# A change to a kernel

A Trainium2 kernel in raw Bass. Each change is traced through the code before it is run; then its result is given, and at the end why.

## The inputs

From the reference program:

~~~python
D_MODEL = 1024
BATCH = 1
SEQ = 256
DEPTH = 1
DEC_BATCH = 1
DEC_SEQ = 512
PAST_LEN = 128
N_META = 16
EPS = 1e-6
D_FF = 2816
SSD_D_INNER = D_MODEL
SSD_HEADDIM = 64
SSD_HEADS = SSD_D_INNER // SSD_HEADDIM
SSD_GROUPS = 4
SSD_STATE = 128
SSD_CONV = 5
SSD_CHUNK = 128
SSD_GN = SSD_GROUPS * SSD_STATE
SSD_CONV_DIM = SSD_D_INNER + 2 * SSD_GN
HG_WIDTH = D_MODEL
HG_HEADDIM = 128
HG_HEADS = HG_WIDTH // HG_HEADDIM
HG_CHUNK = 64
IN_WIDTHS = (SSD_D_INNER, SSD_CONV_DIM, 2 * SSD_HEADS, HG_WIDTH, 2 * HG_WIDTH, HG_WIDTH, HG_WIDTH, 2 * D_MODEL)
IN_COLS = sum(IN_WIDTHS)
kernel_name = 'hybrid_ssd_hgrn2_bidir_encoder'
_drawn_inputs = setup_inputs
def setup_inputs(seed: int = 0) -> dict:
    key = jax.random.key(seed)
    ks = jax.random.split(key, 26)
    nrm = lambda k, shape, scale: jax.random.normal(k, shape, jnp.float32) * scale
    gain = lambda k, shape: 1.0 + 0.05 * jax.random.normal(k, shape, jnp.float32)
    dt0 = jnp.exp(jax.random.uniform(ks[0], (DEPTH, 2, SSD_HEADS), jnp.float32, np.log(1e-3), np.log(1e-1)))
    return {
        'x_prompt': nrm(ks[1], (BATCH, SEQ, D_MODEL), 1.0),
        'x_sample': nrm(ks[2], (DEC_BATCH, DEC_SEQ, D_MODEL), 1.0),
        'meta_tokens': nrm(ks[3], (N_META, D_MODEL), 1.0),
        'ffn1_norm': gain(ks[4], (DEPTH, D_MODEL)),
        'ffn1_w_gate_up': nrm(ks[5], (DEPTH, D_MODEL, 2 * D_FF), D_MODEL ** -0.5),
        'ffn1_w_down': nrm(ks[6], (DEPTH, D_FF, D_MODEL), D_FF ** -0.5),
        'mix_norm': gain(ks[7], (DEPTH, D_MODEL)),
        'w_in': nrm(ks[8], (DEPTH, D_MODEL, IN_COLS), D_MODEL ** -0.5),
        'ssd_conv_w': nrm(ks[9], (DEPTH, SSD_CONV, SSD_CONV_DIM), SSD_CONV ** -0.5),
        'ssd_conv_b': nrm(ks[10], (DEPTH, SSD_CONV_DIM), 0.02),
        'ssd_dt_bias': dt0 + jnp.log(-jnp.expm1(-dt0)),
        'ssd_a_log': jnp.log(jax.random.uniform(ks[11], (DEPTH, 2, SSD_HEADS), jnp.float32, 1.0, 16.0)),
        'ssd_d': gain(ks[12], (DEPTH, SSD_HEADS)),
        'ssd_norm': gain(ks[13], (DEPTH, SSD_D_INNER)),
        'ssd_w_proj': nrm(ks[14], (DEPTH, SSD_D_INNER, D_MODEL), SSD_D_INNER ** -0.5),
        'hg_lb_table': nrm(ks[15], (2, DEPTH + 1, HG_WIDTH), 0.1),
        'hg_norm': gain(ks[16], (DEPTH, HG_WIDTH)),
        'hg_w_proj': nrm(ks[17], (DEPTH, HG_WIDTH, D_MODEL), HG_WIDTH ** -0.5),
        'w_out': nrm(ks[18], (DEPTH, D_MODEL, D_MODEL), D_MODEL ** -0.5),
        'ffn2_norm': gain(ks[19], (DEPTH, D_MODEL)),
        'ffn2_w_gate_up': nrm(ks[20], (DEPTH, D_MODEL, 2 * D_FF), D_MODEL ** -0.5),
        'ffn2_w_down': nrm(ks[21], (DEPTH, D_FF, D_MODEL), D_FF ** -0.5),
        'final_norm': gain(ks[22], (D_MODEL,)),
    }
def setup_inputs(seed=0):
    import zlib
    import numpy as np
    out = dict(_drawn_inputs(seed))
    spreads = {}
    factors = {'ssd_conv_b': 3.891,
     'ssd_d': 5.606,
     'hg_lb_table': 8.0,
     'hg_norm': 4.17,
     'ffn2_norm': 3.323}
    for name, (base, spread) in spreads.items():
        noise = np.random.default_rng([zlib.crc32(name.encode()), seed]).standard_normal(out[name].shape)
        drawn = base * np.exp(spread * noise) if base else spread * noise
        out[name] = __import__('jax').numpy.asarray(drawn.astype(out[name].dtype))
    for name, factor in factors.items():
        out[name] = (out[name] * factor).astype(out[name].dtype)
    return out
~~~

## The kernel

This version passes the check below. Parts that the changes do not touch are left out, as marked.

~~~python
from contextlib import ExitStack
import concourse.bass as bass
from concourse import mybir
P = 128
F32 = mybir.dt.float32
F32R = mybir.dt.float32r
I32 = mybir.dt.int32
ALU = mybir.AluOpType
ACT = mybir.ActivationFunctionType
D = 1024
KT = D // P
D_FF = 2816
N_META, N_P, N_S = 16, 256, 512
NT = N_META + N_P + N_S
NX = N_P + N_S
HEADS, GROUPS, HPG, STATE, PD = 16, 4, 4, 128, 64
# ... lines 17 to 22 left out
Z0, X0, B0, C0, DT0 = 0, D, 2 * D, 2 * D + 512, 3 * D
HQ0 = DT0 + 2 * HEADS
HF0, HI0, HG0, GA0 = HQ0 + D, HQ0 + 3 * D, HQ0 + 4 * D, HQ0 + 5 * D
FF_GROUPS = [(0, 8), (8, 7), (15, 7)]
assert FF_GROUPS[-1][0] + FF_GROUPS[-1][1] == D_FF // P
CI = 2 + N_META + N_P + 2 + N_META + N_S + 2
CO = CI - (TAPS - 1)
CO_META = [0, N_META + N_P + 2]
NC = NX // P
CP = N_P // P
CO_CHUNK = [N_META + P * c + (0 if c < CP else 2 + N_META) for c in range(NC)]
META = NC
FFN_JOBS = sum(2 * n + KT for _, n in FF_GROUPS)
J_DT = FFN_JOBS
J_SSD = J_DT + 1
J_PA = J_SSD + 6 * GROUPS
J_HG = J_PA + 2 * KT
J_PB = J_HG + 5 * HH
# ... lines 41 to 46 stand in the diff
    return ((c0, SPLIT), (SPLIT, NT))
class Tally:
    def __init__(self, eng, sem):
        self.eng, self.sem, self.n, self.stride, self.i, self.start = eng, sem, 0, 0, None, 0
    def add(self, ins):
        ins.then_inc(self.sem, 1)
        self.n += 1
    def wait(self, back=0):
        self.eng.wait_ge(self.sem, lin(self.n - back, self.stride, self.i))
    def enter(self, i, stride):
        self.i, self.stride, self.start = i, stride, self.n
    def leave(self, trips):
        assert self.n - self.start == self.stride, (self.n - self.start, self.stride)
        self.n = self.start + self.stride * trips
        self.i, self.stride = None, 0
def build(nc, x_prompt, x_sample, meta_tokens, ffn1_norm, ffn1_w_gate_up, ffn1_w_down, mix_norm, w_in,
          ssd_conv_w, ssd_conv_b, ssd_dt_bias, ssd_a_log, ssd_d, ssd_norm, ssd_w_proj, hg_lb_table,
          hg_norm, hg_w_proj, w_out, ffn2_norm, ffn2_w_gate_up, ffn2_w_down, final_norm, y_prompt, y_sample):
    ctx = ExitStack()
    with ctx:
        def sb(name, shape, dt=F32, where=ctx):
            return where.enter_context(nc.sbuf_tensor(name, shape, dt))
        def sem(name):
            return ctx.enter_context(nc.semaphore(name))
        xh = sb("xh", [P, KT, NT], F32R)
        xl = sb("xl", [P, KT, NT], F32R)
        raw = [sb(f"raw{s}", [P, KT, P]) for s in range(2)]
        whi = [sb(f"whi{s}", [P, KT, P], F32R) for s in range(2)]
        wlo = [sb(f"wlo{s}", [P, KT, P], F32R) for s in range(2)]
# ... lines 76 to 103 left out
        norm_w = {n: vec_b[:, KT * k:KT * (k + 1)] for k, n in enumerate(["ffn1", "mix", "ssd", "hg", "ffn2", "final"])}
# ... lines 105 to 128 left out
        m_a = scope(lambda new: dict(lo=new("ya_lo", [P, KT, NX], F32R), _pad=new("pad_a", [P, KT * N_META]),
                                     hi=new("ya_hi", [P, KT, NX], F32R)))
        m_h = scope(lambda new: dict(
# ... lines 132 to 136 left out
            lo=new("hlo", [P, 2, 2]), nw=new("hnw", [P, 1]), turn=new("turn", [P, NC]),
# ... lines 138 to 140 left out
        m_b = scope(lambda new: dict(lo=new("yb_lo", [P, KT, NX], F32R), _pad=new("pad_b", [P, KT * N_META]),
                                     hi=new("yb_hi", [P, KT, NX], F32R), mh=new("mh", [P, KT, NX], F32R),
# ... lines 143 to 152 left out
        dif, osq = rs, acc[:, 0:NX]
        slot = [ctx.enter_context(nc.psum_tensor(f"slot{s}", [P, 2 * BANK], F32)) for s in range(2)]
        aux2 = [ctx.enter_context(nc.psum_tensor(f"aux{s}", [P, 2 * BANK], F32)) for s in range(2)]
        out_ps = slot + aux2
        aux = [aux2[b // 2][:, BANK * (b % 2):BANK * (b % 2 + 1)] for b in range(4)]
        h_spill = nc.dram_tensor("h_spill", (P, KT, NX), F32, kind="Internal").ap()
        m_spill = nc.dram_tensor("m_spill", (KT, P, NX), F32, kind="Internal").ap()
        vec_in = sem("vec_in")
        const_ok = sem("const_ok")
        vec_mm = sem("vec_mm")
        lb_sub, lb_exp, dec_ok = sem("lb_sub"), sem("lb_exp"), sem("dec_ok")
        vec_ok = sem("vec_ok")
        x_in = [sem(f"x_in{s}") for s in range(2)]
# ... lines 166 to 172 stand in the diff
        sq_ok, acc_ok = sem("sq_ok"), sem("acc_ok")
        norm_mm, rs_ln, rs_ok = sem("norm_mm"), sem("rs_ln"), sem("rs_ok")
        tmp_ok, xh_ok = sem("tmp_ok"), sem("xh_ok")
        xn_ok = [sem("xn_even"), sem("xn_odd")]
        spill_out, spill_in = sem("spill_out"), sem("spill_in")
        dve_step, act_step, pool_step = sem("dve_step"), sem("act_step"), sem("pool_step")
        dt_exp, dt_ok, dt_mm, dt_tok, dt_sum, dt_dec, dt_all = (
            sem(n) for n in ("dt_exp", "dt_ok", "dt_mm", "dt_tok", "dt_sum", "dt_dec", "dt_all"))
        z_ok, conv_ok, co_ok, tr_mm, tr_ok = (sem(n) for n in ("z_ok", "conv_ok", "co_ok", "tr_mm", "tr_ok"))
        gat_ok, xw_ok, up_mm, up_ok = sem("gat_ok"), sem("xw_ok"), sem("up_mm"), sem("up_ok")
        off_mm, off_ok, yoff_ok = sem("off_mm"), sem("off_ok"), sem("yoff_ok")
        rh_ok, rl_ok, seg_mm, exp_ok = sem("rh_ok"), sem("rl_ok"), sem("seg_mm"), sem("exp_ok")
        cb_mm, cbm_ok, wy_ok = sem("cb_mm"), sem("cbm_ok"), sem("wy_ok")
        xdt_ok, y_mm, yz_ok, ya_ok = sem("xdt_ok"), sem("y_mm"), sem("yz_ok"), sem("ya_ok")
        pa_hi, pa_lo = sem("pa_hi"), sem("pa_lo")
        pm_out, m_in = [sem("pm_out0"), sem("pm_out1")], [sem("m_in0"), sem("m_in1")]
        f_ok, ln_ok, bc_ok, d_ok, e_ok, k_ok, q_ok = (sem(n) for n in ("f_ok", "ln_ok", "bc_ok", "d_ok", "e_ok", "k_ok", "q_ok"))
        ht_mm, ht_ok, kv_mm, kv_ok, a_mm, am_ok, o_mm = (
            sem(n) for n in ("ht_mm", "ht_ok", "kv_mm", "kv_ok", "a_mm", "am_ok", "o_mm"))
        osq_ok, os_mm, ors_ln, ors_ok, yb_ok = (sem(n) for n in ("osq_ok", "os_mm", "ors_ln", "ors_ok", "yb_ok"))
        mg_ok, mh_ok, ml_ok = sem("mg_ok"), sem("mh_ok"), sem("ml_ok")
        out_mm, out_ok = sem("out_mm"), [sem("out_ok0"), sem("out_ok1")]
        out_done = [sem("out_done0"), sem("out_done1")]
# ... lines 196 to 200 left out
        def wait(eng, sem_, n, v, G):
            if G[1] is not None or v + n * G[0] > 0:
                eng.wait_ge(sem_, lin(v + n * G[0], n, G[1]))
        H_BANKS = [[(0, -1)], [(1, 3), (1, 11)], [(0, 0), (0, 4), (1, 2), (1, 10)], [(0, 1), (0, 5), (1, 1), (1, 9)],
                   [(0, 2), (0, 6), (1, 8)], [(0, 7), (1, 7)], [(0, 8), (1, 6)], [(0, 9), (1, 5)], [(0, 10)]]
        H_UPD = [v for b in H_BANKS for v in b]
        H_END = [sum(map(len, H_BANKS[:u + 1])) for u in range(len(H_BANKS))]
        X_TILES = [(meta_tokens, 0, N_META, 0)] + [(x_prompt[0], P * c, P, N_META + P * c) for c in range(CP)] + \
            [(x_sample[0], P * c, P, N_META + N_P + P * c) for c in range(NC - CP)]
        FFNS = [(0, f1, 0, ffn1_w_gate_up[0], ffn1_w_down[0]), (J_FF2, f2, N_META, ffn2_w_gate_up[0], ffn2_w_down[0])]
        def ffn_groups(j0):
            out = []
            for n, (f, k) in enumerate(FF_GROUPS):
# ... lines 214 to 225 stand in the diff
            rows = lambda v: v.rearrange("a (t p) -> (a t) p", p=P)
            for k in range(TAPS):
                sp.dma_start(f1["va"][16 * k:16 * (k + 1), :], ssd_conv_w[0, k].rearrange("(t p) -> t p", p=P)).then_inc(vec_in, 16)
            sp.dma_start(f1["va"][80:96, :], rows(ssd_conv_b)).then_inc(vec_in, 16)
            sp.dma_start(f1["va"][96:128, :], hg_lb_table.rearrange("d l (t p) -> (d l t) p", p=P)).then_inc(vec_in, 16)
            for k, v in enumerate((ffn1_norm, mix_norm, ssd_norm, hg_norm, ffn2_norm)):
                sp.dma_start(f1["vb"][KT * k:KT * (k + 1), :], rows(v)).then_inc(vec_in, 16)
            sp.dma_start(f1["vb"][5 * KT:6 * KT, :], final_norm.rearrange("(t p) -> t p", p=P)).then_inc(vec_in, 16)
            sp.dma_start(dtb[:, :], ssd_dt_bias.rearrange("a d h -> (d h) a")).then_inc(vec_in, 16)
            sp.dma_start(alog[:, :], ssd_a_log.rearrange("a d h -> (d h) a")).then_inc(vec_in, 16)
            sp.dma_start(drow[:, :], ssd_d.broadcast_to([P, HEADS])).then_inc(vec_in, 16)
            for n, (src, r, k, _) in enumerate(X_TILES):
                if n >= 2:
                    sp.wait_ge(x_mm, n - 1)
                sp.dma_start(f1["io"][n % 2][0:k, :], src[r:r + k, :]).then_inc(x_in[n % 2], 16)
                if n < 2:
                    load(FFNS[0][3][:, D_FF * n:D_FF * n + P], KT, n)
            def ffn(j0, _m, _c0, w_gu, w_down):
                for n, f, k, jg, jd in ffn_groups(j0):
                    first = 1 if jg == 0 else 0
                    with sp.Fori(first, k) as i:
                        load(w_gu[:, at(i, P, f * P)], KT, jg if jg >= 2 else 2, 2, i if jg >= 2 else i - 1)
                        load(w_gu[:, at(i, P, f * P + D_FF)], KT, jg + 1 if jg >= 2 else 3, 2, i if jg >= 2 else i - 1)
                    with sp.Fori(0, KT // 2) as i:
                        for c in range(2):
                            load(w_down[P * f:P * (f + k), at(i, 2 * P, c * P)], k, jd + c, 2, i)
# ... lines 252 to 265 stand in the diff
                        load(W[:, at(i, 2 * P, off + a * P)], KT, J_HG + 5 * a + c, 10, i)
            with sp.Fori(0, KT // 2) as i:
                for c in range(2):
                    load(W[:, at(i, 2 * P, GA0 + D + c * P)], KT, J_PB + c, 4, i)
                for c in range(2):
                    load(hg_w_proj[0][:, at(i, 2 * P, c * P)], KT, J_PB + 2 + c, 4, i)
            with sp.Fori(0, KT // 2) as i:
                for c in range(2):
                    load(w_out[0][:, at(i, 2 * P, c * P)], KT, J_WO + c, 2, i)
            ffn(*FFNS[1])
            for c in range(NC):
                dst = y_prompt[0] if c < CP else y_sample[0]
                r = P * c if c < CP else P * (c - CP)
                sp.wait_ge(out_ok[c % 2], c // 2 + 1)
                sp.dma_start(dst[r:r + P, :], f2["io"][c % 2][:, :]).then_inc(out_done[c % 2], 16)
            for s in range(2):
                sp.wait_ge(out_done[s], 16 * (NC // 2))
        @block.tensor
# ... lines 284 to 290 stand in the diff
                    for t in range(k):
                        if ready:
                            if q == 0:
                                pe.wait_ge(ready[0], ready[2] + t)
                            if q == len(order) - 1:
                                low = ready[1]
                                if isinstance(low, list):
                                    pe.wait_ge(low[t % 2], (ready[2] - 1) // 2 + t // 2 + 1)
                                else:
                                    pe.wait_ge(low, ready[2] + t)
                        for p, (w, x) in enumerate(products):
                            for u, v in halves(c0):
                                mm = pe.matmul(slot[b][:, PC + u:PC + v], w[b][:, t, :], x[:, t, u + off:v + off],
                                               start=(t == 0 and p == 0 and q == 0),
                                               stop=(t == k - 1 and q == len(order) - 1 and p == len(products) - 1))
                mm.then_inc(dense_done, 1)
# ... lines 307 to 311 left out
            def ffn(j0, m, c0, r, nf):
                for n, f, k, jg, jd in ffn_groups(j0):
                    if n == 0:
                        for c in range(2):
                            job(KT, xh, xl, c0, 0, jg + c, ready=(xh_ok, xn_ok, KT * r + 1), late=(c == 0))
                    with pe.Fori(1 if n == 0 else 0, k) as i:
                        for c in range(2):
                            job(KT, xh, xl, c0, 0, jg + c, 2, i)
                    with pe.Fori(0, KT // 2) as i:
                        for c in range(2):
                            job(k, m["ah"], m["al"], c0, 0, jd + c, 2, i, (a_hi_ok, a_ok, nf + f + 1))
# ... lines 323 to 326 left out
            for n, (_, _, k, _) in enumerate(X_TILES):
# ... lines 328 to 338 left out
            job(KT, xh, xl, 0, 0, J_DT, ready=(xh_ok, xn_ok, KT + 1), late=True)
            dtf, daf = m_dt[5], m_dt[6]
            def dt_part():
                pe.wait_ge(rs_ln, 2)
                pe.wait_ge(dt_ok, 2)
                for c in range(NC + 1):
                    k, t = (P, N_META + P * c) if c < NC else (N_META, 0)
                    for q, v in enumerate((dtf, daf)):
# ... lines 347 to 368 left out
            def ssd_states(G):
                wait(pe, yz_ok, 2 * NC, 0, G)
                wait(pe, tr_ok, NC + 2, NC + 2, G)
                for n, (d, c) in enumerate(S_UPD):
                    q, k = (c - META, N_META) if c >= META else (c + 2, P)
                    wait(pe, xw_ok, len(S_UPD), n + 1, G)
                    if n == 8:
                        wait(pe, up_ok, len(S_UPD), 2, G)
                    h = 2 * P * (n % 2)
                    mm = pe.matmul(aux[UP_BANK[n // 2]][:, h:h + 2 * P], m_s["xbt"][0:k, q, 2 * P:3 * P], xws[n][0:k, :],
                                   start=True, stop=True)
                    if n % 2:
                        mm.then_inc(up_mm, 1)
                wait(pe, up_ok, len(S_UPD), len(S_UPD), G)
                wait(pe, co_ok, 4, 4, G)
                wait(pe, tr_ok, NC + 2, NC + 2, G)
                for c in range(NC):
                    t = CO_CHUNK[c]
                    mm = pe.matmul(aux[2 + c // 4][:, P * (c % 4):P * (c % 4 + 1)], m_s["co"][2][:, t:t + P], m_s["co"][3][:, t:t + P],
                                   start=True, stop=True)
                mm.then_inc(cb_mm, 1)
                for c in range(NC):
                    if c >= 2:
                        wait(pe, off_ok, NC, c - 1, G)
                    t = CO_CHUNK[c]
                    for d in range(2):
                        if not (d == 1 and c in (CP - 1, NC - 1)):
                            mm = pe.matmul(aux[c % 2][:, 2 * P * d:2 * P * (d + 1)], m_s["co"][3][:, t:t + P], m_s["prev"][d][:, c, :],
                                           start=True, stop=True)
                    mm.then_inc(off_mm, 1)
            def ssd_step(k, G):
# ... lines 400 to 403 left out
                for u in units:
# ... lines 405 to 409 left out
                    for p, v in enumerate((m_s["rh"], m_s["rl"])):
# ... lines 411 to 423 left out
                                mm = pe.matmul(aux[3][PD * (hh % 2):PD * (hh % 2 + 1), h:h + P], m_s["xdt"][c % 2][d][:, PD * hh:PD * (hh + 1)],
                                               m_s["e"][(2 * c + d) % 4][:, hh, :], start=False, stop=(d == 1), skip_group_check=True)
                if outs:
                    mm.then_inc(y_mm, 1)
            def ssd_job(c, G):
                job(KT, xh, xl, 0 if c < 4 else N_META, 0, J_SSD + 6 * G[0] + c, 6, G[1])
            first = (0, None)
            for c in range(5):
                ssd_job(c, first)
                if c == 2:
                    dt_part()
            pe.wait_ge(dt_all, 1)
# ... lines 436 to 456 stand in the diff
            for k in range(2, 5):
                ssd_step(k, last)
            norm_sum(2, N_META)
            for c in range(2, 4):
                job(KT, m_a["hi"], m_a["lo"], N_META, -N_META, J_PA + c, ready=(pa_hi, pa_lo, 1), late=(c == 2))
            with pe.Fori(1, KT // 2) as i:
                gated(J_PA, m_a["hi"], m_a["lo"], (pa_hi, pa_lo, 1), i)
            def hg_job(j, c, i=None):
                job(KT, xh, xl, 0 if c < 3 else N_META, 0, J_HG + 5 * j + c, 10, i)
            def hg_turn(j, i=None):
                s = j % 2
                pe.wait_ge(k_ok, lin(4 * (j + 1), 8, i))
                pe.wait_ge(ors_ln, lin(j, 2, i))
                pe.wait_ge(yb_ok, lin(j, 2, i))
                for n, (v, blocks) in enumerate(((m_h["v"][s], (0, 1, 2, 3)), (m_h["v"][s], (4, 5, META)),
# ... lines 472 to 475 left out
                    for q, c in enumerate(blocks):
# ... lines 477 to 479 left out
            def hg_states(j, first, last, i=None):
                pe.wait_ge(ht_ok, lin(6 * j + 6, 12, i))
                for u in range(first, last):
                    if u >= 4:
                        pe.wait_ge(kv_ok, lin(len(H_UPD) * j + H_END[u - 4], 2 * len(H_UPD), i))
                    for q, (d, c) in enumerate(H_BANKS[u]):
# ... lines 486 to 536 left out
            with pe.Fori(0, HH // 2 - 1) as i:
# ... lines 538 to 540 left out
            job(KT, xh, xl, N_META, 0, J_PB)
# ... lines 542 to 544 left out
            job(KT, xh, xl, N_META, 0, J_PB + 1)
            hg_sums(HH - 1)
            for c in range(2, 4):
                job(KT, m_b["hi"], m_b["lo"], N_META, -N_META, J_PB + c, ready=(pa_hi, pa_lo, KT + 1), late=(c == 2))
            with pe.Fori(1, KT // 2) as i:
                gated(J_PB, m_b["hi"], m_b["lo"], (pa_hi, pa_lo, KT + 1), i)
            with pe.Fori(0, KT // 2) as i:
                for c in range(2):
                    job(KT, m_b["mh"], m_b["ml"], N_META, -N_META, J_WO + c, 2, i, (mh_ok, ml_ok, 1))
# ... lines 554 to 570 left out
        def _(act):
            own = Tally(act, act_step)
            def split(s, n=0, i=None):
# ... lines 574 to 576 left out
                act.activation(whi[s % 2][:, :, :], raw[s % 2][:, :, :], ACT.Copy).then_inc(w_hi, 1)
# ... lines 578 to 586 left out
            def normed(r, c0):
                for t in range(KT):
                    act.wait_ge(tmp_ok, KT * r + t + 1)
                    act.activation(xh[:, t, c0:], nb[t % 4][:, c0:], ACT.Copy).then_inc(xh_ok, 1)
# ... lines 591 to 593 left out
            def down(m, c0, s, r, last):
                def pair(s, i, end=False):
                    for c in range(2):
                        if not (end and c == 1):
                            split(s + c + 1, 2, i)
                        if last:
                            act.wait_ge(slot_free[(s + c) % 2], lin((s + c) // 2 + 1, 1, i))
                            t = c if i is not None else KT - 2 + c
                            square(m["h"][:, t, c0:] if i is None else m["h"][:, bass.ds(i * 2 + c, 1), c0:],
                                   c, r, c0, t, 2, i)
                if s + KT == JOBS:
                    with act.Fori(0, KT // 2 - 1) as i:
                        pair(s, i)
                    pair(s + KT - 2, None, True)
                else:
                    with act.Fori(0, KT // 2) as i:
                        pair(s, i)
            def ffn(j0, m, c0, r):
                for n, f, k, jg, jd in ffn_groups(j0):
                    with act.Fori(0, k) as i:
# ... lines 614 to 623 left out
            for n, (_, _, k, t) in enumerate(X_TILES):
# ... lines 625 to 651 left out
            def ssd_split(c, G):
                split(J_SSD + 6 * G[0] + c + 1, 6, G[1])
            def ssd_read(c, G):
                s = J_SSD + 6 * G[0] + c
# ... lines 656 to 692 left out
            with act.Fori(0, GROUPS - 1) as g:
                G, N = (0, g), (1, g)
                for k in range(4):
                    ssd_split(k, N)
                    if k:
                        convolved(k - 1, N)
                    ssd_read(k, N)
                    ssd_step(k, G)
                ssd_split(4, N)
                convolved(3, N)
                ssd_turn(N)
                ssd_read(4, N)
                ssd_split(5, N)
                ssd_read(5, N)
            def parts(hi, src, ready):
                act.wait_ge(ready, KT)
                for t in range(KT):
                    act.activation(hi[:, t, :], src[:, t, :], ACT.Copy).then_inc(pa_hi, 1)
            def sigmoid(s, c, i=None):
                read_out(s + c, 4, i, gate[c], ACT.Sigmoid, N_META)
            last = (GROUPS - 1, None)
            split(J_PA + 1)
            ssd_step(0, last)
            ssd_step(1, last)
            split(J_PA + 2)
            ssd_step(2, last)
            ssd_step(3, last)
            act.wait_ge(yz_ok, 2 * NC * GROUPS)
            sigmoid(J_PA, 0)
            sigmoid(J_PA, 1)
            split(J_PA + 3)
            parts(m_a["hi"], m_s["ya"], ya_ok)
            rms(2, N_META)
            split(J_PA + 4)
            with act.Fori(1, KT // 2) as i:
                split(J_PA + 1, 4, i)
                sigmoid(J_PA, 0, i)
                split(J_PA + 2, 4, i)
                sigmoid(J_PA, 1, i)
                split(J_PA + 3, 4, i)
                split(J_PA + 4, 4, i)
# ... lines 734 to 759 left out
            def hg_turn(j, i=None):
                vt, kt = m_h["vt"], m_h["kt"]
                for n, (dst, c, m) in enumerate(((vt, 0, 0), (vt, 4, 1), (kt[0], 0, 0), (kt[0], 4, 1), (kt[1], 0, 0), (kt[1], 4, 0))):
# ... lines 763 to 805 left out
            with act.Fori(0, HH // 2 - 1) as i:
# ... lines 807 to 819 left out
            def merged(c, i):
                act.wait_ge(mg_ok, lin(c + 1, 2, i))
                act.activation(m_b["mh"][:, c:c + 1, :] if i is None else m_b["mh"][:, bass.ds(i * 2 + c, 1), :], prod[c], ACT.Copy).then_inc(mh_ok, 1)
            parts(m_b["hi"], m_h["yb"], yb_ok)
# ... lines 824 to 826 left out
            with act.Fori(1, KT // 2) as i:
# ... lines 828 to 846 left out
        def _(dve):
# ... lines 848 to 858 left out
            def normed(h, w, r, q, c0):
                dve.wait_ge(rs_ok, r + 1)
                def low(t):
                    dve.wait_ge(xh_ok, KT * q + t + 1)
                    dve.tensor_tensor(xl[:, t, c0:], nb[t % 4][:, c0:], xh[:, t, c0:].bitcast(F32), ALU.subtract).then_inc(xn_ok[1], 1)
                for t in range(KT):
# ... lines 865 to 868 left out
                    if t in (2, 4, 6):
                        low(t - 1)
                low(KT - 1)
            def down(m, c0, s, r, last, scale):
                with dve.Fori(0, KT // 2) as i:
# ... lines 874 to 880 left out
            def ffn(j0, m, c0, r, nf):
                for n, f, k, jg, jd in ffn_groups(j0):
                    with dve.Fori(0, k) as i:
# ... lines 884 to 890 left out
                        dve.tensor_tensor(m["al"][:, bass.ds(i, 1), c0:], m["p"][:, c0:], m["ah"][:, bass.ds(i, 1), c0:].bitcast(F32),
                                          ALU.subtract).then_inc(a_ok, 1)
# ... lines 893 to 901 left out
            for q in range(2):
                ins = dve.tensor_tensor(lbs[:, 1 + q], lbt[:, :, q, :], lbs[:, 0], ALU.subtract)
# ... lines 904 to 919 left out
            for n, (_, _, k, t) in enumerate(X_TILES):
# ... lines 921 to 952 left out
            dve.wait_ge(dt_mm, 1)
            both = aux[0][:, 0:64 * NC].rearrange("p (c q h) -> p c q h", q=2, h=2 * HEADS)
            flat = lambda v: v.rearrange("p c d h -> p c (d h)")
            dve.tensor_copy(flat(da_t[:, 0:NC]), both[:, :, 1, :]).then_inc(dt_tok, 1)
            dve.tensor_copy(flat(da_t[0:N_META, NC:NC + 1]), aux[0][0:N_META, 64 * NC + 32:64 * NC + 64]).then_inc(dt_tok, 1)
            dve.tensor_copy(flat(dt_t[:, 0:NC]), both[:, :, 0, :]).then_inc(dt_tok, 1)
            dve.tensor_copy(flat(dt_t[0:N_META, NC:NC + 1]), aux[0][0:N_META, 64 * NC:64 * NC + 32]).then_inc(dt_tok, 1)
            dve.wait_ge(dt_tok, 4)
            one(dve.tensor_copy(da_hi[:, :, :, :], da_t[:, 0:NC]))
            own.add(dve.tensor_tensor(da_lo[:, :, :, :], da_t[:, 0:NC], da_hi[:, :, :, :].bitcast(F32), ALU.subtract))
            dve.wait_ge(dt_dec, 4)
            own.add(dve.tensor_tensor(w_t[0:N_META, META, 0, :], w_t[0:N_META, META, 0, :], dt_t[0:N_META, META, 0, :], ALU.mult))
# ... lines 965 to 970 stand in the diff
            U = len(S_UPD)
            ca, prev = m_s["ca"], m_s["prev"]
            def some(v, step, n, G, off=0):
                a = step * G[0] + off
                return v[..., a:a + n] if G[1] is None else v[..., bass.ds(G[1] * step + a if a else (G[1] + 1) * step - step, n)]
            def conv_vectors(G):
                wait(dve, co_ok, 4, 0, G)
                for c, (step, n, off) in ((0, (2, 2, 0)), (2, (1, 1, 8)), (3, (1, 1, 12))):
                    own.add(dve.tensor_copy(m_s["gw"][:, :, c:c + n], some(cw, step, n, G, off)))
                own.wait()
            def convolve(c, G):
                s = J_SSD + 6 * G[0] + c
# ... lines 983 to 986 left out
                for k in range(1, TAPS):
                    ins = dve.scalar_tensor_tensor(ca[:, :], ci[:, k:k + CO], m_s["gw"][:, k, c:c + 1], ca[:, :], ALU.mult, ALU.add)
                    if k < TAPS - 1:
                        one(ins)
                ins.then_inc(conv_ok, 1)
            def scan_vectors(G):
                wait(dve, rl_ok, 2 * NC, 0, G)
                wait(dve, xw_ok, U, 0, G)
                wait(dve, xdt_ok, 2 * NC, 0, G)
                for dst, src in (("gd", drow), ("gdt", dt_t[:, 0:NC]), ("gcd", cd_t), ("gec", ec_t),
                                 ("gah", da_hi[:, :, :, :].bitcast(F32)), ("gal", da_lo[:, :, :, :].bitcast(F32))):
                    own.add(dve.tensor_copy(m_s[dst][...], some(src, HPG, HPG, G)))
# ... lines 999 to 1005 stand in the diff
                        dst = prev[d][:, 0 if c == META else CP if c > META else c - 1, :]
                        wait(dve, up_mm, U // 2, n // 2 + 1, G)
                        dve.tensor_copy(dst, up).then_inc(up_ok, 1)
                    else:
                        dst = prev[d][:, c + 1 if d == 0 else c - 1, :]
                        wait(dve, up_ok, U, n, G)
# ... lines 1012 to 1017 stand in the diff
                    for d in range(1 + two):
                        ins = dve.tensor_tensor(heads4(prev[d][:, c, :]), heads4(aux[c % 2][:, 2 * P * d:2 * P * (d + 1)]),
                                                wide(m_s["gec"][:, c, d, :]), ALU.mult)
                        if d < two:
                            own.add(ins)
                    ins.then_inc(off_ok, 1)
                wait(dve, off_ok, NC, NC, G)
                for u, v in ((0, CP - 1), (CP, NC - 1)):
                    own.add(dve.tensor_tensor(yoff[:, u:v, :], yoff[:, u:v, :], prev[1][:, u:v, :], ALU.add))
                own.wait()
                one(dve.tensor_tensor(prev[1].rearrange("p c (h q) -> p c h q", h=HPG),
                                      m_s["xbt"][:, 2:NC + 2, 0:2 * P].rearrange("p c (h q) -> p c h q", h=HPG),
                                      m_s["gd"][:, :].unsqueeze(1).unsqueeze(3).broadcast_to([P, NC, HPG, PD]), ALU.mult))
                dve.tensor_tensor(yoff[:, :, :], yoff[:, :, :], prev[1][:, :, :], ALU.add).then_inc(yoff_ok, 1)
                wait(dve, yoff_ok, 1, 1, G)
                wait(dve, cb_mm, 1, 1, G)
                for d in range(2):
                    for u, v in ((0, 4), (4, NC)):
                        dve.tensor_tensor(cbm[:, d, u:v, :], aux[2 + u // 4][:, 0:P * (v - u)].rearrange("p (c t) -> p c t", t=P),
                                          incl[d][:, :].unsqueeze(1).broadcast_to([P, v - u, P]), ALU.mult).then_inc(cbm_ok, 1)
# ... lines 1038 to 1043 left out
            def gates(chunks, G):
                for c in chunks:
                    wait(dve, y_mm, 4, Y_STEP[c], G)
                    for q in range(2):
                        s = J_SSD + 6 * G[0] + 4 + q
# ... lines 1049 to 1066 left out
                    dve.tensor_tensor(acc[:, N_META:], acc[:, N_META:], rs[:, N_META:], ALU.add).then_inc(acc_ok, 1)
                    wait(dve, acc_ok, 2, 9 * 2 + 2 + q, G)
                    ya = some(m_s["ya"].rearrange("p t n -> p n t"), 2, 1, G, q).rearrange("p n t -> p t n")
                    dve.tensor_scalar(ya, ys[q], m_s["gn"][:, q:q + 1], None, ALU.mult).then_inc(ya_ok, 1)
            first, last = (0, None), (GROUPS - 1, None)
            conv_vectors(first)
            scan_vectors(first)
            for c in range(4):
                convolve(c, first)
            ssd_states(first)
            with dve.Fori(0, GROUPS - 1) as g:
                G, N = (0, g), (1, g)
                own.enter(g, 3 + 4 * (TAPS - 1) + 2 + 7 + 6 + 4 + 3)
# ... lines 1080 to 1092 stand in the diff
                gates(S_STEPS[k][1], last)
                masked(k, last)
            weighted(last)
            def low_parts(m, src, base):
                for t in range(KT):
                    dve.wait_ge(pa_hi, base + t + 1)
                    dve.tensor_tensor(m["lo"][:, t, :], src[:, t, :], m["hi"][:, t, :].bitcast(F32), ALU.subtract).then_inc(pa_lo, 1)
            low_parts(m_a, m_s["ya"], 0)
            dve.wait_ge(rs_ok, 3)
            with dve.Fori(0, KT // 2) as i:
                own.enter(i, 2)
                for c in range(2):
                    j = J_PA + 2 + c
# ... lines 1106 to 1122 left out
            def of(j, i):
                return slice(j, j + 1) if i is None else bass.ds(i * 2 + j, 1)
            def hg_gates(j, d, i=None):
# ... lines 1126 to 1128 left out
                own.add(dve.tensor_copy(m_h["lo"][:, d, 0:1], oml[:, d, of(j, i)]))
                own.add(dve.tensor_copy(m_h["lo"][:, d, 1:2], lb[:, d, of(j, i)]))
                own.wait()
                dve.wait_ge(slot_free[jj % 2], lin(jj // 2 + 1, 5, i))
                one(dve.tensor_scalar(f[:, c0:], f[:, c0:], m_h["lo"][:, d, 0:1], m_h["lo"][:, d, 1:2], ALU.mult, ALU.add))
                dve.tensor_scalar(k_[:, c0:], f[:, c0:], -1.0, 1.0, ALU.mult, ALU.add).then_inc(f_ok, 1)
            def hg_sums(j, d, i=None):
# ... lines 1136 to 1147 left out
                dve.tensor_tensor(main(dif), main(b_), main(b_)[:, :, mid:mid + 1].broadcast_to([P, 2 * NC, 64]),
                                  ALU.subtract).then_inc(d_ok, 1)
                if d == 0:
                    own.add(dve.tensor_tensor(f[:, 0:N_META], b_[:, N_META - 1:N_META].broadcast_to([P, N_META]), b_[:, 0:N_META],
                                              ALU.subtract))
                dve.tensor_tensor(main(f), main(b_)[:, :, end:end + 1].broadcast_to([P, 2 * NC, 64]), main(b_),
                                  ALU.subtract).then_inc(d_ok, 1)
# ... lines 1155 to 1166 left out
            def hg_states(j, first, last, i=None):
# ... lines 1168 to 1172 left out
                for u, q, (d, c) in ((u, q, v) for u in range(first, last) for q, v in enumerate(H_BANKS[u])):
# ... lines 1174 to 1197 left out
            def hg_out(j, i=None):
# ... lines 1199 to 1203 left out
                yj = m_h["yb"][:, j, :] if i is None else m_h["yb"][:, bass.ds(i * 2 + j, 1), :]
# ... lines 1205 to 1221 left out
            with dve.Fori(0, HH // 2 - 1) as i:
# ... lines 1223 to 1231 left out
            with dve.Fori(0, KT // 2) as i:
                for c in range(2):
# ... lines 1234 to 1244 left out
                    dve.tensor_tensor(m_b["ml"][:, t, :], prod[c], m_b["mh"][:, t, :].bitcast(F32), ALU.subtract).then_inc(ml_ok, 1)
# ... lines 1246 to 1260 left out
        def _(pool):
            own = Tally(pool, pool_step)
            def low(s, n=0, i=None):
                pool.wait_ge(w_hi, lin(s + 1, n, i))
                pool.tensor_tensor(wlo[s % 2][:, :, :], raw[s % 2][:, :, :], whi[s % 2][:, :, :].bitcast(F32), ALU.subtract).then_inc(w_lo, 1)
# ... lines 1266 to 1270 left out
            sel = lambda out, fill, op, mult, step, base: own.add(pool.affine_select(
                out=out, in_=out, compare_op=op, fill=fill, base=base, pattern=[[step, P]], channel_multiplier=mult))
# ... lines 1273 to 1288 left out
            def lows(s, count):
                with pool.Fori(0, count // 2) as i:
                    low(s, 2, i)
                    low(s + 1, 2, i)
                if count % 2:
                    low(s + count - 1)
            def normed(q, c0):
                for t in range(0, KT, 2):
                    pool.wait_ge(xh_ok, KT * q + t + 1)
                    pool.tensor_tensor(xl[:, t, c0:], nb[t % 4][:, c0:], xh[:, t, c0:].bitcast(F32), ALU.subtract).then_inc(xn_ok[0], 1)
            low(0)
# ... lines 1300 to 1305 left out
            low(J_DT + 1)
            h4 = lambda v: v.rearrange("p (h q) -> p h q", h=HPG)
            def ssd_weighted(G):
                wait(pool, gat_ok, 2, 2, G)
                wait(pool, up_mm, len(S_UPD) // 2, 0, G)
                for n, (d, c) in enumerate(S_UPD):
# ... lines 1312 to 1322 left out
            def steps(k, G):
                for u in S_STEPS[k][0]:
                    c, d = S_UNITS[u]
                    wait(pool, y_mm, 4, Y_STEP[c - 2] if c >= 2 else 0, G)
                    pool.tensor_tensor(h4(m_s["xdt"][c % 2][d][:, :]), h4(m_s["xbt"][:, c + 2, 0:2 * P]),
                                       m_s["gdt"][:, c, d, :].unsqueeze(2).broadcast_to([P, HPG, PD]), ALU.mult).then_inc(xdt_ok, 1)
            def ssd_low(c, G):
                low(J_SSD + 6 * G[0] + c + 1, 6, G[1])
            for c in range(5):
                ssd_low(c, (0, None))
            ssd_weighted((0, None))
            ssd_low(5, (0, None))
            with pool.Fori(0, GROUPS - 1) as g:
# ... lines 1336 to 1348 stand in the diff
                if k == 1:
                    low(J_PA + 1)
                steps(k, last)
            low(J_PA + 2)
            def store_pair(i=None):
                low(J_PA + 3, 4, i)
                low(J_PA + 4, 4, i)
                for c in range(2):
                    j = J_PA + 2 + c
                    pool.wait_ge(slot_free[j % 2], lin(j // 2 + 1, 2, i))
                    dst = m_spill[c:c + 1] if i is None else m_spill[bass.ds(i * 2 + c, 1)]
                    pool.dma_start(dst.rearrange("a p n -> p (a n)"), prod[c]).then_inc(pm_out[c], 16)
            store_pair()
            with pool.Fori(1, KT // 2) as i:
                low(J_PA + 1, 4, i)
                low(J_PA + 2, 4, i)
# ... lines 1365 to 1375 left out
            def hg_step(j, i=None):
                for c in range(4):
                    low(J_HG + 5 * (j + 1) + c + 1, 10, i)
                hg_queries(j + 1, 0, i)
                low(J_HG + 5 * (j + 2), 10, i)
                hg_queries(j + 1, 1, i)
            hg_step(-1)
            with pool.Fori(0, HH // 2 - 1) as i:
# ... lines 1384 to 1386 left out
            with pool.Fori(0, KT // 2) as i:
                low(J_PB + 1, 4, i)
                low(J_PB + 2, 4, i)
# ... lines 1390 to 1393 left out
                low(J_PB + 3, 4, i)
                low(J_PB + 4, 4, i)
# ... lines 1396 to 1400 left out
_INS = ["x_prompt", "x_sample", "meta_tokens", "ffn1_norm", "ffn1_w_gate_up", "ffn1_w_down", "mix_norm", "w_in",
        "ssd_conv_w", "ssd_conv_b", "ssd_dt_bias", "ssd_a_log", "ssd_d", "ssd_norm", "ssd_w_proj", "hg_lb_table",
        "hg_norm", "hg_w_proj", "w_out", "ffn2_norm", "ffn2_w_gate_up", "ffn2_w_down", "final_norm"]
_OUTS = [(1, 256, 1024), (1, 512, 1024)]
def kernel(**inputs):
# ... lines 1406 to 1415 left out
    for n, shape in enumerate(_OUTS):
# ... lines 1417 to 1420 left out
~~~

## The check

Each version is built for the chip and then run in the instruction-level simulator with its race detector on. The run must end, and the outputs must be finite and agree with the reference within bounds. A version can fail by a data race, a semaphore race, a deadlock, NaN or inf, wrong values, a read of memory that it has not written, or a refusal by the build. The simulator fills memory that was never written with NaN and refuses most reads of bytes that still belong to an earlier tile. The race detector takes semaphore waits and drains, with what follows from them, as order. Queue order serves between TensorE's matmuls and transposes, except in the row-tile case below; on another engine it does not order a compute instruction's write after an earlier compute instruction's read, whatever the distance. It also counts as data races, when nothing orders them, two engines on one PSUM bank and 32-partition quadrant, reads included; two matmuls from different row tiles of one tiling mode into one bank and quadrant; and two Pool instructions in which different Q7 cores both read or both write the same 16 partitions, the cores being counted from each operand's start partition. A wait on an engine's compute instruction covers its earlier compute instructions. Most reads of SBUF or PSUM bytes last written under another tensor's name are refused, padding included.

## Change 1, to the kernel above

~~~diff
--- before.py
+++ after.py
@@ -41,6 +41,8 @@
 J_WO = J_PB + 2 * KT
 J_FF2 = J_WO + KT
 JOBS = J_FF2 + FFN_JOBS
+LOD0, LOD1 = J_SSD + 7, J_SSD + 6 * GROUPS
+LODS = LOD1 - LOD0 + 1
 def lin(s, n=0, i=None):
     return s if i is None else i * n + s
 def halves(c0):
@@ -166,7 +168,7 @@
         x_mm = sem("x_mm")
         x_ok = sem("x_ok")
         raw_in = [sem(f"raw_in{s}") for s in range(2)]
-        w_hi, w_lo = sem("w_hi"), sem("w_lo")
+        w_hi, w_lo, w_lod = sem("w_hi"), sem("w_lo"), sem("w_lod")
         dense_done = sem("dense_done")
         slot_free = [sem(f"slot_free{s}") for s in range(2)]
         a_hi_ok, a_ok = sem("a_hi_ok"), sem("a_ok")
@@ -214,12 +216,17 @@
                 out.append((n, f, k, j0, j0 + 2 * k))
                 j0 += 2 * k + KT
             return out
+        def low_ready(eng, s, n=0, i=None):
+            if LOD0 <= s <= LOD1:
+                eng.wait_ge(w_lod, lin(s - LOD0 + 1, n, i))
+            else:
+                eng.wait_ge(w_lo, lin(s + 1 - (LODS if s > LOD1 else 0), n, i))
         block = ctx.enter_context(nc.Block())
         @block.sync
         def _(sp):
             def load(src, k, s, n=0, i=None):
                 if s >= 2:
-                    sp.wait_ge(w_lo, lin(s - 1, n, i))
+                    low_ready(sp, s - 2, n, i)
                 sp.dma_start(raw[s % 2][:, 0:k, :], src.rearrange("(k p) m -> p k m", p=P)).then_inc(raw_in[s % 2], 16)
             def at(i, step, base):
                 return bass.ds(i * step + base if base else (i + 1) * step - step, P)
@@ -252,14 +259,22 @@
             ffn(*FFNS[0])
             W = w_in[0]
             load(W[:, DT0:DT0 + P], KT, J_DT)
-            with sp.Fori(0, GROUPS) as g:
-                for c, (off, step) in enumerate(((X0, 2 * P), (X0 + P, 2 * P), (B0, P), (C0, P), (Z0, 2 * P), (Z0 + P, 2 * P))):
-                    load(W[:, at(g, step, off)], KT, J_SSD + c, 6, g)
-            with sp.Fori(0, KT // 2) as i:
+            S_COLS = ((X0, 2 * P), (X0 + P, 2 * P), (B0, P), (C0, P), (Z0, 2 * P), (Z0 + P, 2 * P))
+            for g in range(2):
+                for c, (off, step) in enumerate(S_COLS):
+                    load(W[:, off + g * step:off + g * step + P], KT, J_SSD + 6 * g + c)
+            with sp.Fori(0, GROUPS - 2) as g:
+                for c, (off, step) in enumerate(S_COLS):
+                    load(W[:, at(g, step, off + 2 * step)], KT, J_SSD + 12 + c, 6, g)
+            for c in range(2):
+                load(W[:, GA0 + c * P:GA0 + (c + 1) * P], KT, J_PA + c)
+            for c in range(2):
+                load(ssd_w_proj[0][:, c * P:(c + 1) * P], KT, J_PA + 2 + c)
+            with sp.Fori(0, KT // 2 - 1) as i:
                 for c in range(2):
-                    load(W[:, at(i, 2 * P, GA0 + c * P)], KT, J_PA + c, 4, i)
+                    load(W[:, at(i, 2 * P, GA0 + (c + 2) * P)], KT, J_PA + 4 + c, 4, i)
                 for c in range(2):
-                    load(ssd_w_proj[0][:, at(i, 2 * P, c * P)], KT, J_PA + 2 + c, 4, i)
+                    load(ssd_w_proj[0][:, at(i, 2 * P, (c + 2) * P)], KT, J_PA + 6 + c, 4, i)
             with sp.Fori(0, HH // 2) as i:
                 for a in range(2):
                     for c, off in enumerate((HF0, HF0 + D, HI0, HQ0, HG0)):
@@ -284,7 +299,7 @@
         def _(pe):
             def job(k, hi, lo, c0, off, s, n=0, i=None, ready=None, late=False):
                 b = s % 2
-                pe.wait_ge(w_lo, lin(s + 1, n, i))
+                low_ready(pe, s, n, i)
                 pe.wait_ge(slot_free[b], lin(s // 2, n // 2, i))
                 order = (((whi, hi), (wlo, hi)), ((whi, lo),)) if late else (((whi, hi), (whi, lo), (wlo, hi)),)
                 for q, products in enumerate(order):
@@ -436,21 +451,23 @@
             ssd_turn(first)
             ssd_job(5, first)
             ssd_states(first)
+            ssd_job(0, (1, None))
             with pe.Fori(0, GROUPS - 1) as g:
                 G, N = (0, g), (1, g)
                 for k in range(5):
-                    ssd_job(k, N)
+                    if k:
+                        ssd_job(k, N)
                     ssd_step(k, G)
                 ssd_turn(N)
                 ssd_job(5, N)
                 ssd_states(N)
+                ssd_job(0, (2, g))
             def gated(s, hi, lo, ready, i):
                 for c in range(2):
                     job(KT, xh, xl, N_META, 0, s + c, 4, i)
                 for c in range(2, 4):
                     job(KT, hi, lo, N_META, -N_META, s + c, 4, i, ready)
             last = (GROUPS - 1, None)
-            job(KT, xh, xl, N_META, 0, J_PA)
             ssd_step(0, last)
             ssd_step(1, last)
             job(KT, xh, xl, N_META, 0, J_PA + 1)
@@ -965,6 +982,9 @@
             own.wait()
             dve.tensor_tensor(w_t[:, 0:NC], w_t[:, 0:NC], dt_t[:, 0:NC], ALU.mult).then_inc(dt_all, 1)
             dve.wait_ge(dt_all, 1)
+            def low(s, n, i):
+                dve.wait_ge(w_hi, lin(s + 1, n, i))
+                dve.tensor_tensor(wlo[s % 2][:, :, :], raw[s % 2][:, :, :], whi[s % 2][:, :, :].bitcast(F32), ALU.subtract).then_inc(w_lod, 1)
             def wide(v):
                 return v.unsqueeze(2).broadcast_to([P, HPG, PD])
             heads4 = lambda v: v.rearrange("p (h q) -> p h q", h=HPG)
@@ -999,7 +1019,7 @@
                 dve.tensor_copy(m_s["gw_t"][:, 0:NC, :, :], some(w_t[:, 0:NC], HPG, HPG, G)).then_inc(gat_ok, 1)
                 dve.tensor_copy(m_s["gw_t"][0:N_META, META, 0, :], some(w_t[0:N_META, META, 0, :], HPG, HPG, G)).then_inc(gat_ok, 1)
                 own.wait()
-            def ssd_states(G):
+            def ssd_states(G, s=None):
                 for n, (d, c) in enumerate(S_UPD):
                     up = aux[UP_BANK[n // 2]][:, 2 * P * (n % 2):2 * P * (n % 2 + 1)]
                     if c >= META or (d == 1 and c in (CP - 1, NC - 1)):
@@ -1012,6 +1032,8 @@
                         one(dve.tensor_tensor(heads4(dst), heads4(prev[d][:, c, :]), wide(m_s["gcd"][:, c, d, :]), ALU.mult))
                         wait(dve, up_mm, U // 2, n // 2 + 1, G)
                         dve.tensor_tensor(dst, dst, up, ALU.add).then_inc(up_ok, 1)
+                if s is not None:
+                    low(s, 6, G[1])
                 for c in range(NC):
                     wait(dve, off_mm, NC, c + 1, G)
                     two = c not in (CP - 1, NC - 1)
@@ -1080,13 +1102,15 @@
                 conv_vectors(N)
                 for k in range(4):
                     decays(k, G)
+                    low(J_SSD + 6 + k + 1, 6, g)
                     gates(S_STEPS[k][1], G)
                     convolve(k, N)
                     masked(k, G)
+                low(J_SSD + 6 + 5, 6, g)
                 scan_vectors(N)
                 gates(S_STEPS[4][1], G)
                 weighted(G)
-                ssd_states(N)
+                ssd_states(N, J_SSD + 6 + 6)
                 own.leave(GROUPS - 1)
             for k in range(5):
                 decays(k, last)
@@ -1336,13 +1360,10 @@
                 G, N = (0, g), (1, g)
                 decays(0, G)
                 for k in range(4):
-                    ssd_low(k, N)
                     steps(k, G)
                     if k < 3:
                         decays(k + 1, G)
-                ssd_low(4, N)
                 ssd_weighted(N)
-                ssd_low(5, N)
             last = (GROUPS - 1, None)
             for k in range(4):
                 decays(k, last)
~~~

### Trace

1. The hunks, in order.
- Constants: `LOD0 = J_SSD + 7`, `LOD1 = J_SSD + 6 * GROUPS`, `LODS`.
- A new semaphore, `w_lod`.
- `low_ready(eng, s, n, i)` picks `w_lod` or `w_lo` from the base `s`. `load` on SP now waits through it for job s-2.
- SP loads: groups 0 and 1 are unrolled, groups 2 and 3 looped; the first J_PA quartet is peeled and the loop shortened.
- PE `job` waits through `low_ready`.
- PE `ssd_job(0, ...)` moves to before the loop and to the end of each trip; the separate `job(..., J_PA)` is removed.
- DVE gains `low`, which writes `wlo[s % 2]` and increments `w_lod`.
- DVE `ssd_states` takes an optional job number and calls `low` with it.
- The DVE loop makes six `low` calls per trip.
- The Pool loop loses its six `ssd_low` calls per trip.

2. Numbers. `FFN_JOBS` is 2·(8+7+7) + 3·8 = 68, so J_DT = 68 and J_SSD = 69. J_PA = 69 + 24 = 93 and J_HG = 93 + 16 = 109. Therefore LOD0 = 76, LOD1 = 93 and LODS = 18. LOD1 equals J_PA.

3. Who makes each low part? Pool still runs `low(J_DT + 1)` (69), `ssd_low(0..4, (0, None))` (70 to 74) and `ssd_low(5, ...)` (75). Next it runs `low(J_PA + 1)` (94). DVE at g=0 runs `low(J_SSD + 6 + k + 1, 6, g)` for 76 to 79, then 80, then 81 inside `ssd_states`. At g=1 it runs 82 to 87, and at g=2 88 to 93. That makes 18 increments of `w_lod` in all, one for each job from 76 to 93. Counts on `w_lo`: after job 75 it is 76, and after job 94 it is 77 = 94 + 1 - 18. The two series agree with `low_ready` for any real job number.

4. Does `low_ready` see the real job number? It tests `LOD0 <= s <= LOD1` in Python on the base `s`, while the real job is s + n·i. Each call inside a loop therefore needs a base in the same class as all its trips.

5. SP calls. The unrolled groups give s = 69 to 80 with no index, so s-2 = 67 to 78 is classed directly; s = 78 waits for `w_lod` ≥ 1. The loop has bases 81 to 86, so s-2 = 79 to 84 with n = 6. At g=0 the waits are `w_lod` 4 to 9, and at g=1 10 to 15. Peeled J_PA: s = 93 and 94 wait for `w_lod` 16 and 17, s = 95 waits for `w_lod` 18, and s = 96 waits for `w_lo` 77. The J_PA loop has bases 97 to 100, so s-2 = 95 to 98, above LOD1: `w_lo` 78 + 4i and so on. The columns `off + 2 * step` and `(c + 2) * P` continue the sequence. HG, PB, WO and FFN2 bases are above 93. FFN1 bases and trips stay below 76. SP closes.

6. PE calls in the SSD loop. `ssd_job(0, (1, None))` is job 75: `w_lo` ≥ 76, met by Pool. In the loop, k = 1 to 4 have bases 76 to 79 and job 5 has base 80, all in range. `ssd_job(0, (2, g))` has base 81: `w_lod` ≥ 6, 12, 18. At g=2 that is job 93, which replaces the removed J_PA job. It runs with c0 = 0 rather than N_META, so it additionally writes 16 meta columns of the slot. The consumer is `sigmoid`, through `read_out(..., N_META)`, so the extra columns do not alter the gate. The J_PA weights are loaded by SP under s = 93, matching.

7. New DVE writes. Could `low` overwrite `wlo` while PE still reads it for job s-2? DVE waits for `w_hi` ≥ s+1, which comes from ACT's `split(s)`. The first lines of `split` are left out, but ACT overwrites `whi[s % 2]` there, the other operand of that same PE job, and Pool's `low` relies on the identical wait. The raw buffer is refilled by SP only after `w_lod`. The operands are SBUF views starting at partition 0, fp32 for the two inputs and float32r for the output `wlo`, which suits VectorE. `low` adds nothing to `own`, so `own.enter` and `own.leave` keep their counts.

8. Is there a cycle inside the SSD loop? At g=0, DVE's `low(76)` needs ACT's `ssd_split(0, N)`, the first act of ACT's trip. PE's job 76 needs that `low` after `ssd_step(0, G)`. DVE's `low(80)` needs ACT's `ssd_split(4, N)`, which follows ACT's step 3. DVE's `low(81)` follows the state updates and needs `ssd_split(5, N)`, which follows ACT's read of job 79; PE issues job 79 before `ssd_step(4, G)`. PE's off products run ahead of job 81 and wait for `off_ok`, which DVE raises after `low(81)`; `low(81)` does not need job 81. No cycle shows in the printed lines.

9. PE after the loop: `job(..., J_PA + 1)` has s = 94, `w_lo` ≥ 77, met. `J_PA + 2` and `J_PA + 3` have no index: `w_lo` 78 and 79, met by `store_pair()`.

10. The J_PA loop on PE is unchanged text: `with pe.Fori(1, KT // 2) as i: gated(J_PA, m_a["hi"], m_a["lo"], ...)`. In `gated`, `job(KT, xh, xl, N_META, 0, s + c, 4, i)` for c = 0 calls `low_ready(pe, 93, 4, i)`. The test `76 <= 93 <= 93` is true, so the emitted wait is `eng.wait_ge(w_lod, lin(93 - 76 + 1, 4, i))`, that is `w_lod` ≥ 18 + 4i. At i = 1 the real job is 97 and the wait asks for 22; at i = 2 it asks for 26, and at i = 3 for 30.

11. Can `w_lod` reach 22? Its only `then_inc` is in DVE's `low`, a name the change introduces. The calls are the six per trip over three trips, and the last stand-alone groups make none. `ssd_states(first)` passes no `s`. The value stops at 18. The low part of job 97 is made by Pool's `low(J_PA + 4, 4, i)`, printed in `store_pair`, and that raises `w_lo`. PE therefore stands at job 97 for ever. For c = 1 the base is 94 and the wait is right, so only the J_PA base is misclassed; SP escaped through its peeled quartet.

12. The consequence: ACT's `sigmoid(J_PA, 0, i)` at i = 1 needs job 97, DVE and Pool need later results of that half, and SP soon runs out of freed raw buffers. The engines all wait. `gated(J_PB, ...)` has bases above 93 and would be sound.

13. Weighing. The DVE `low` writes, the moved job and the SP waits close as far as the printed lines go. The PE wait of step 10 is certain on every schedule, since no instruction can raise `w_lod` above 18. It is met after the SSD section, before any output is written. The forecast is a hang on `w_lod` at the first trip of the J_PA `gated` loop.

Verdict before the run: it deadlocks (chance of passing: 3 in 100).

### Result

The version deadlocked.

~~~text
DeadlockException: Deadlock detected!
simulate(): machine quiescent with 8 timeline(s) still parked — deadlock:
  The program has branches, so an instruction said to be still to come may never run.
  Core 0: PE is stuck at I-11169 (FusedRegOps, just before kernel.py:318): w_lod (Sem115) is 18 and must be >= 22. Everything found on this core that adds to it has run; DVE I-9021 (TensorTensor, kernel.py:987) is the last in program order.
  Core 0: SP is stuck at I-11115 (FusedRegOps, just before kernel.py:230): w_lo (Sem114) is 81 and must be >= 82. PL I-10816 (TensorTensor, kernel.py:1289) adds 1 on each pass of its loop, and PL is stuck in that loop at I-10820; 32 more instructions would add to it.
  Core 0: ACT is stuck at I-7295 (Activation, kernel.py:597): dense_done (Sem116) is 97 and must be >= 98. PE I-3265 (Matmult, kernel.py:318) would add 1, but comes 48 instructions after I-11169, where PE is stuck; 47 more instructions would add to it.
  Core 0: PL is stuck at I-10820 (TensorTensor, kernel.py:1289): w_hi (Sem113) is 99 and must be >= 100. ACT I-7291 (Activation, kernel.py:594) adds 1 on each pass of its loop, and ACT is stuck in that loop at I-7295; 46 more instructions would add to it.
  Core 0: DVE is stuck at I-9197 (TensorTensor, kernel.py:1131): slot_free1 (Sem118) is 48 and must be >= 49. ACT I-7295 (Activation, kernel.py:597) would add 1, but ACT is stuck at it; 21 more instructions would add to it.
~~~

## Trying a fix

Step 10 found this fault: PE's parked wait on w_lod, 18 against 22, is its job 97, first trip of the J_PA gated loop; the other four engines wait behind it. The repair gives that loop a base above LOD1; the printed J_PB and J_WO loops already have one.

~~~diff
--- before.py
+++ after.py
@@ -477,6 +477,6 @@
             for c in range(2, 4):
                 job(KT, m_a["hi"], m_a["lo"], N_META, -N_META, J_PA + c, ready=(pa_hi, pa_lo, 1), late=(c == 2))
-            with pe.Fori(1, KT // 2) as i:
-                gated(J_PA, m_a["hi"], m_a["lo"], (pa_hi, pa_lo, 1), i)
+            with pe.Fori(0, KT // 2 - 1) as i:
+                gated(J_PA + 4, m_a["hi"], m_a["lo"], (pa_hi, pa_lo, 1), i)
             def hg_job(j, c, i=None):
                 job(KT, xh, xl, 0 if c < 3 else N_META, 0, J_HG + 5 * j + c, 10, i)
~~~

Bases 97 to 100 with trips 0 to 2 still name jobs 97 to 108. Slot parity is the same, and the slot_free count 48 + 2i equals the old 46 + 2i one trip later. Job 97 now waits for w_lo 80, which Pool had passed at 81. The ready waits carry no index. What remains is a race or wrong value in the second half that the hang hid, through the moved job 93 or the DVE writes; that seems unlikely. Chance of passing: 88 in 100.

The patched version passed the check.

The pass confirms that the J_PA loop's waits can now be met and that, in the simulator, the moved job 93 and the DVE writes of `wlo` bring no second fault; the patched version was not run on a chip. The patch cures the fault, adds no order and keeps the whole change. `low_ready` still judges a loop by its base, so a later loop call that crosses a class limit would meet the same trap.

## Why change 1 failed

A test made in Python while the kernel is built sees the base of a loop call and not its trips, so where it picks between two semaphores, as in `low_ready`, base and trips must lie in one class. That rule comes from the code. Before the change `w_lo` counted every job, so there was nothing to choose. A chip would hang too (not run): the Trainium skill's page "Debugging Trainium Hangs" names unsatisfiable semaphore waits as a cause.

The trace in hindsight. Step 10 decided it, with step 11, and both hold. One step is false in part: step 9 says "`w_lo` 78 and 79, met by `store_pair()`". Job 95, count 78, is made by `low(J_PA + 2)`, called before `store_pair`; of the two jobs only job 96, count 79, is made inside it. Steps 6, 7 and 8 leaned on left-out lines of `read_out`, ACT's `split` and the step functions. The patched version's pass supports them for the simulator.

To carry over. When a change splits one counting semaphore into two and picks between them at build time from a loop call's base index, check that every trip's real index falls in the base's class, above all where a base equals the range's last member and the loop starts at 1.
